# A change to a kernel

A Trainium2 kernel in Tile for eight cores. Each change is traced through the code before it is run; then its result is given, and at the end why.

## The inputs

From the reference program:

~~~python
D_MODEL = 2048
BATCH = 1
SEQ = 512
DEPTH = 1
D_MIX = D_MODEL
D_LRU = D_MIX // 2
D_RWKV = D_MIX - D_LRU
LRU_HEADS = 4
LRU_HEAD_DIM = D_LRU // LRU_HEADS
CONV_WIDTH = 4
LRU_C = 8.0
RWKV_HEAD_DIM = 64
RWKV_HEADS = D_RWKV // RWKV_HEAD_DIM
W_LORA = 64
A_LORA = 64
G_LORA = 160
RWKV_PROJ_W = 3 * D_RWKV + W_LORA + A_LORA + G_LORA
IN_W = 2 * D_LRU + RWKV_PROJ_W
D_FF = -(-8 * D_MODEL // (3 * 256)) * 256
N_MOD = 6
RMS_EPS = 1e-6
GN_EPS = 64e-5
L2_EPS = 1e-12
kernel_name = "hybrid_rglru_rwkv7_adaln_layer"
_IN_SPLITS = [D_LRU, 2 * D_LRU]
_RWKV_SPLITS = [int(s) for s in np.cumsum([D_RWKV, D_RWKV, D_RWKV, W_LORA, A_LORA])]
_first_inputs = setup_float32
~~~

The reference program's inputs, by name, type and shape, before any split over the cores:

~~~text
x: bfloat16 [1, 512, 2048]
c: bfloat16 [1, 2048]
w_ada: bfloat16 [1, 2048, 12288]
b_ada: bfloat16 [1, 12288]
norm_mix_g: bfloat16 [1, 2048]
w_in: bfloat16 [1, 2048, 5408]
conv_w: bfloat16 [1, 4, 1024]
conv_b: bfloat16 [1, 1024]
lru_wa: bfloat16 [1, 4, 256, 256]
lru_ba: bfloat16 [1, 1024]
lru_wx: bfloat16 [1, 4, 256, 256]
lru_bx: bfloat16 [1, 1024]
lru_lambda: bfloat16 [1, 1024]
rwkv_mu: bfloat16 [1, 3360]
rwkv_w0: bfloat16 [1, 1024]
rwkv_w2: bfloat16 [1, 64, 1024]
rwkv_a0: bfloat16 [1, 1024]
rwkv_a2: bfloat16 [1, 64, 1024]
rwkv_g2: bfloat16 [1, 160, 1024]
rwkv_k_k: bfloat16 [1, 1024]
rwkv_k_a: bfloat16 [1, 1024]
rwkv_r_k: bfloat16 [1, 16, 64]
rwkv_ln_g: bfloat16 [1, 1024]
rwkv_ln_b: bfloat16 [1, 1024]
w_out: bfloat16 [1, 2048, 2048]
norm_ffn_g: bfloat16 [1, 2048]
w_gu: bfloat16 [1, 2048, 11264]
w_down: bfloat16 [1, 5632, 2048]
final_norm_g: bfloat16 [2048]
~~~

## The kernel

This version passes the check below. Parts that the changes do not touch are left out, as marked.

~~~python
import concourse.bass as bass
from concourse import mybir
BF = mybir.dt.bfloat16
F32 = mybir.dt.float32
ACT = mybir.ActivationFunctionType
OP = mybir.AluOpType
AX = mybir.AxisListType
R8 = ("core_a", "core_b", "hbm")
GRP = [list(range(8))]
P = 128
T = 512
EXPM = -0.6065306597126334
K = 1024
def input_shard_spec():
    row = (None, R8)
    return {
        "norm_mix_g": row, "norm_ffn_g": row, "final_norm_g": (R8,),
        "conv_b": row, "lru_ba": row, "lru_bx": row, "lru_lambda": row,
        "rwkv_w0": row, "rwkv_a0": row, "rwkv_k_k": row, "rwkv_k_a": row,
        "rwkv_ln_g": row, "rwkv_ln_b": row,
        "conv_w": (None, None, R8), "rwkv_r_k": (None, R8, None),
        "rwkv_w2": (None, None, R8), "rwkv_a2": (None, None, R8), "rwkv_g2": (None, None, R8),
# ... lines 23 to 26 left out
def bc(ap, shape):
    return ap.broadcast_to(shape)
def kernel(tc, ins, outs):
    nc = tc.nc
    v, s, g, pe, sy = nc.vector, nc.scalar, nc.gpsimd, nc.tensor, nc.sync
    ds = bass.ds
# ... lines 33 to 36 left out
    ):
        EN = mybir.EngineType
# ... lines 39 to 41 left out
        def B(i, shape=None, dt=F32):
            cnt[0] += 1
            return psp.tile(shape or [P, 512], dt, name=f"b{i}_{cnt[0]}", offset=i * 2 * K)
        def L(shape, dt, name, off):
            return big.tile(shape, dt, name=name, offset=int(off * K))
        xnA = L([P, 8, 16, 64], BF, "xnA", 0)
        wam = L([P, 16, 2, 256], BF, "wam", 16)
# ... lines 49 to 55 left out
        wr = L([P, 16, P], BF, "wr", 77.5)
        wv = L([P, 16, P], BF, "wv", 81.5)
        wlru = L([P, 16, P], BF, "wlru", 85.5)
        wgt = L([P, 16, P], BF, "wgt", 89.5)
        ya = L([P, 8, T], BF, "ya", 94)
        yb = L([P, 8, T], BF, "yb", 102)
        u_all = L([P, 8, T], BF, "u_all", 110)
        wout = L([P, 16, 256], BF, "wout", 118)
        lo_all = L([P, 3, 8, 64], BF, "lo_all", 126)
        idf = cst.tile([P, P], F32, name="idf")
        idb = cst.tile([P, P], BF, name="idb")
        nidb = cst.tile([P, P], BF, name="nidb")
        bdb = cst.tile([P, P], BF, name="bdb")
        cent = cst.tile([P, P], BF, name="cent")
        bd64 = cst.tile([P, P], BF, name="bd64")
        onb = cst.tile([P, P], BF, name="onb")
        onf = cst.tile([P, P], F32, name="onf")
        mk2 = cst.tile([P, 2, P], BF, name="mk2")
        mkn = cst.tile([P, P], BF, name="mkn")
# ... lines 75 to 80 left out
        pid = nc.partition_id()
        DEP = mybir.DependencyInfo(mybir.DependencyClass.Sync, mybir.DependencyReason.DATA)
# ... lines 83 to 85 left out
        def ld(dst, src, after=(), depth=3):
            i = sy.dma_start(out=dst, in_=src)
            for a_ in after:
                tc.add_manual_dep(raw(i), iname(a_), DEP, reason="order")
            if len(lds) >= depth:
                tc.add_manual_dep(raw(i), iname(lds[-depth]), DEP, reason="throttle")
            lds.append(i)
            return i
        def ldt(dst, src, **kw):
            return sy.dma_start(out=dst, in_=src)
        tokt = cst.tile([1, 16], F32, name="tokt")
        ntok = [0]
        def token():
            i = g.memset(tokt[:, ntok[0]:ntok[0] + 1], 0.0)
            ntok[0] += 1
            return i
        cT = cst.tile([P, 16], BF, name="cT")
        sy.dma_start(out=cT[:], in_=ins["c"][0].rearrange("(p k) -> p k", k=16))
        nrow = cst.tile([4, P], BF, name="nrow")
# ... lines 105 to 110 left out
        brow = cst.tile([6, 256], BF, name="brow")
        sy.dma_start(out=brow[:], in_=ins["b_ada"][0].rearrange("(m c) -> m c", m=6)[:, ds(pid * 256, 256)])
        xin = ins["x"][0].rearrange("(a p) f -> p a f", p=P)
        row2 = cst.tile([14, P], BF, name="row2")
# ... lines 115 to 121 left out
        win = ins["w_in"][0].rearrange("(k p) c -> p k c", p=P)
        def wload(w_, o_, after=(), n=2):
            e_ = 16 // n
            for q in range(n):
                ld(w_[:, q * e_:(q + 1) * e_], win[:, q * e_:(q + 1) * e_, ds(pid * P + o_, P)], after)
        w2p = cst.tile([P, P], BF, name="w2p")
        a2p = cst.tile([P, P], BF, name="a2p")
        g2a = cst.tile([P, P], BF, name="g2a")
        g2b = cst.tile([P, P], BF, name="g2b")
        row3 = cst.tile([7, P], BF, name="row3")
        wa_ = cst.tile([P, 2, P], BF, name="wa_")
        wx_ = cst.tile([P, 2, P], BF, name="wx_")
        xown = cst.tile([P, 4, 256], BF, name="xown")
        fgb = cst.tile([P, 256], BF, name="fgb")
        gfb = cst.tile([P, 256], BF, name="gfb_b")
# ... lines 137 to 146 left out
        mAK = cst.tile([P, 2, 64], BF, name="mAK")
        mAB = cst.tile([P, 2, 64], BF, name="mAB")
        mPN = cst.tile([P, 64], BF, name="mPN")
        id2 = cst.tile([P, 64], BF, name="id2")
# ... lines 151 to 157 left out
        gne = cst.tile([P, 1], F32, name="gne")
        rme = cst.tile([P, 1], F32, name="rme")
        v.memset(gne[:], 64e-5)
        v.memset(rme[:], 1e-6)
        nhf = cst.tile([P, 1], F32, name="nhf")
        v.memset(nhf[:], -0.5)
        gsa = cst.tile([P, 8, 2, 2], F32, name="gsa")
        shfa = cst.tile([P, 8, 2], BF, name="shfa")
        lo_s = cst.tile([P, 3, 64], BF, name="lo_s")
        cc1 = tc.collective(replica_groups=GRP, shared_outs=[xnA[:], gsa[:], lo_all[:], u_all[:], ya[:], shfa[:], yb[:]], sems=9)
        cc = cc1.__enter__()
        sem = list(cc.sems)
        def bcast(cx, dst, src, pat, sm):
            inc = cx.remote_dma_broadcast_einops(dst, src, remote_sem=sm, repeat=pat)
            cx.wait_inc(sm, inc, acquire=[dst])
        cs = cst.tile([P, 16], BF, name="cs")
        s.activation(cs[:], cT[:], ACT.Silu)
        s.preload_act_table_set("sigmoid_and_others")
        ssq = cst.tile([64, 2], F32, name="ssq")
        rsx = cst.tile([64, 1], F32, name="rsx")
# ... lines 178 to 193 left out
        col1 = cst.tile([P, 16], F32, name="col1")
# ... lines 195 to 203 left out
        mod4 = cst.tile([P, 2, 2], F32, name="mod4")
        v.tensor_tensor(mod4[:], pa[:, 0:4].rearrange("p (m t) -> p m t", m=2), bada[:, 0:2], OP.add)
        gs = cst.tile([P, 2, 2], F32, name="gs")
# ... lines 207 to 210 left out
        t0 = token()
        cc.wait_inc(sem[5], xinc[0], acquire=[xnA[:, :, 0:8]])
        cc.wait_inc(sem[0], ginc, acquire=[gsa[:]])
        cc.wait_inc(sem[8], xinc[1], acquire=[xnA[:, :, 8:16]])
        for q in range(2):
            ld(wlo[:, 8 * q:8 * q + 8], win[:, 8 * q:8 * q + 8, 5120:5408], (t0,))
# ... lines 217 to 219 left out
        for k in range(16):
            G_ = gsa[:, k // 2, 0, k % 2:k % 2 + 1]
            S_ = gsa[:, k // 2, 1, k % 2:k % 2 + 1]
# ... lines 223 to 230 left out
        def h1(n):
            return rec.tile([P, T], BF, tag="h1", bufs=10, name=n)
        def R_(shape, dt, n):
            return rec.tile(shape, dt, name=n)
        def l2(n):
            return rec.tile([P, T], F32, tag="l2", bufs=5, name=n)
        prf = cst.tile([P, 24], F32, name="prf")
# ... lines 238 to 240 left out
        omu = cst.tile([P, 6], F32, name="omu")
        v.tensor_scalar(omu[:], prf[:, 0:6], -1.0, 1.0, OP.mult, OP.add)
        ka1 = cst.tile([P, 1], F32, name="ka1")
        v.tensor_scalar(ka1[:], prf[:, 7:8], -1.0, 1.0, OP.mult, OP.add)
        def pc(i):
            return prf[:, i:i + 1]
        MU, KK, KA, W0, A0, CW, CB, BA, BX, LAM, LNG, LNB, RKP = 0, 6, 7, 8, 9, 10, 14, 15, 16, 17, 18, 19, 20
        def proj(w_, p_, ks):
            for k in ks:
                pe.matmul(p_[:], lhsT=w_[:, k], rhs=hT[:, k, 2:514], start=k == 0, stop=k == 15)
        def mix(src, i, out, tmp):
            s.activation(tmp[:], src[:], ACT.Identity, scale=omu[:, i:i + 1])
            v.tensor_copy(out[:, 0:1], tmp[:, 0:1])
            v.scalar_tensor_tensor(out[:, 1:T], src[:, 0:T - 1], pc(MU + i), tmp[:, 1:T], OP.mult, OP.add)
        mixA = L([P, T], F32, "mixA", 35)
        mixB = L([P, T], F32, "mixB", 37)
# ... lines 257 to 262 left out
        E3p = R_([P, 8, 66], BF, "E3p")
        v.memset(E3p[:, :, 0:1], 1.0)
        v.tensor_copy(hown[:], hT[:, :, ds(pid * 64 + 1, 65)])
        plo = B(0)
        plo3 = plo[:, 0:195].rearrange("p (i t) -> p i t", i=3)
        for i, o_ in enumerate((0, 128, 160)):
            for k in range(16):
                pe.matmul(plo[:, i * 65:i * 65 + 65], lhsT=wlo[:, k, o_:o_ + P], rhs=hown[:, k], start=k == 0, stop=k == 15)
# ... lines 271 to 279 left out
        t1k = token()
        pk = B(1)
        proj(wk, pk, range(16))
        fq = []
        def fill(n):
            for _ in range(n):
                if fq:
                    fq.pop(0)()
        def bg(w_, p_):
            for k in range(16):
                fq.append(lambda k=k: proj(w_, p_, (k,)))
        for q in range(2):
            ld(wv[:, 8 * q:8 * q + 8], win[:, 8 * q:8 * q + 8, ds(pid * P + 4096, P)], (t1k,) if q else ())
        ldt(g2a[:], ins["rwkv_g2"][0][0:128], depth=4)
        ldt(g2b[96:128], ins["rwkv_g2"][0][128:160], depth=5)
        wload(wlru, 0)
        for i, n in enumerate(("conv_b", "lru_ba", "lru_bx", "lru_lambda")):
            ldt(row3[i:i + 1], ins[n][0:1], depth=4 + i)
        ldt(row3[4:5], ins["rwkv_ln_g"][0:1], depth=4)
        ldt(row3[5:6], ins["rwkv_ln_b"][0:1], depth=4)
        ldt(row3[6:7], ins["rwkv_r_k"][0].rearrange("h k -> (h k)").unsqueeze(0), depth=4)
        wload(wr, 2048)
        wload(wgt, 1024)
        ldt(wa_[:], ins["lru_wa"][0, 0].rearrange("(k p) c -> p k c", p=P), depth=4)
        ldt(wx_[:], ins["lru_wx"][0, 0].rearrange("(k p) c -> p k c", p=P), depth=4)
        pv = B(4)
        proj(wv, pv, range(8))
        km = h1("km")
        mix(pk, 1, km, mixA)
        kkr = L([P, T], BF, "kkr", 46)
        v.tensor_scalar(kkr[:], km[:], pc(KK), None, OP.mult)
        sq = L([P, T], BF, "sq", 47)
        v.tensor_tensor(sq[:], kkr[:], kkr[:], OP.mult)
        lo_f = [lo_all[:, i].rearrange("p r t -> p (r t)") for i in range(3)]
        pw, pav = B(2), B(3)
        psq = B(5)
        pe.matmul(psq[:], lhsT=bdb[:], rhs=sq[:], start=True, stop=True)
        pe.matmul(pw[:], lhsT=w2p[:], rhs=lo_f[0], start=True, stop=True)
        pe.matmul(pav[:], lhsT=a2p[:], rhs=lo_f[0], start=True, stop=True)
        s.activation(sw[:], pw[:], ACT.Sigmoid, bias=pc(W0))
        av = h1("av")
        s.activation(av[:], pav[:], ACT.Sigmoid, bias=pc(A0))
        s.preload_act_table_set("natural_log_exp_and_others")
        v.tensor_tensor_scan(Gp[:], cm[:], sw[:], 0.0, OP.mult, OP.add)
        v.tensor_scalar(rn[:], psq[:], 1e-24, None, OP.max)
        s.activation(rn[:], rn[:], ACT.Ln)
        s.activation(rn[:], rn[:], ACT.Exp, scale=-0.5)
        E2 = h1("E2")
        s.activation(E3p[:, :, 1:65], Gp[:].rearrange("p (c t) -> p c t", t=64), ACT.Exp, scale=EXPM)
# ... lines 329 to 331 left out
        c8 = lambda t_: t_[:].rearrange("p (c t) -> p c t", t=64)
        al = h1("al")
        v.tensor_tensor(al[:], kkr[:], rn[:], OP.mult)
        ar = R_([P, 2, 8, 64], BF, "ar")
# ... lines 336 to 339 left out
        kp = h1("kp")
# ... lines 341 to 344 left out
        def low(n):
            return tc.high_priority(offset=-n)
        vm = R_([P, T], BF, "vm")
        proj(wv, pv, range(8, 16))
        mix(pv, 2, vm, mixA)
        pg = B(6)
        gT = R_([P, T], BF, "gT")
        pe.matmul(pg[:], lhsT=g2a[:], rhs=lo_f[1], start=True, stop=False)
        pe.matmul(pg[:], lhsT=g2b[:], rhs=lo_f[2], start=False, stop=True)
        s.copy(gT[:], pg[:])
        AB1 = R_([P, 2, 4, 64], BF, "AB1")
        AK = R_([P, 2, 2, 4, 64], BF, "AK")
        def rot(n):
            return rec.tile([P, 2, 4, 64], BF, tag=n, bufs=2, name=n)
        def tsl(c):
            return slice(c * 64, c * 64 + 64)
        hsl = [slice(0, 64), slice(64, 128)]
        m4 = lambda m_: bc(m_.unsqueeze(1).unsqueeze(1), [P, 2, 4, 64])
        pp4 = lambda p_, w: p_[:, :, w * 256:w * 256 + 256].rearrange("p h (j t) -> p h j t", j=4)
        pPP = B(2, [P, 2, 512])
        PN, PT0 = rot("PN"), R_([P, 2, 4, 64], BF, "PT0")
        def pair(dst, w, lf, rf):
            for j in range(4):
                for a in range(2):
                    c = 2 * j + a
                    for h in range(2):
                        pe.matmul(dst[hsl[a], h, w * 256 + j * 64:w * 256 + j * 64 + 64], lhsT=lf(h, c), rhs=rf(h, c), start=True, stop=True)
        f_al = lambda h, c: ar[hsl[h], 0, c]
        f_rr = lambda h, c: ar[hsl[h], 1, c]
        f_bh = lambda h, c: bh[hsl[h], tsl(c)]
        f_kh = lambda h, c: kh[hsl[h], tsl(c)]
        pair(pPP, 0, f_al, f_bh)
        pair(pPP, 1, f_bh, f_al)
        v.tensor_tensor(PN[:], pp4(pPP, 0), m4(mPN[:]), OP.mult)
        v.tensor_tensor(PT0[:], pp4(pPP, 1), m4(mAB[:, 0]), OP.mult)
        TTb = rot("TTb")
        v.tensor_tensor(TTb[:], PT0[:], m4(id2[:]), OP.add)
        pAK0 = B(0, [P, 2, 512])
        pair(pAK0, 0, f_kh, f_al)
        plru, pr3, pgt, pr = B(7), B(5), B(5), B(6)
        pe.matmul(pr3[:, 0:7], lhsT=row3[:], rhs=idb[0:7, 0:7], start=True, stop=True)
        v.tensor_copy(prf[:, 14:21], pr3[:, 0:7])
        hb = cst.tile([P, 2], F32, name="hb")
        v.tensor_scalar(hb[:], prf[:, 15:17], 0.5, None, OP.mult)
        bg(wlru, plru)
        bg(wr, pr)
        bg(wgt, pgt)
        uf = l2("uf")
        ub = h1("ub")
        rk, rm, gl = h1("rk"), h1("rm"), R_([P, T], BF, "gl")
        rkb = cst.tile([P, P], BF, name="rkb")
        g.tensor_scalar(rkb[:], bdb[:], pc(RKP), None, OP.mult)
        g.tensor_scalar(gl[:], gT[:], pc(LNG), 0.0, OP.mult, OP.add)
        def conv():
            v.tensor_scalar(uf[:], plru[:], pc(CW + 3), pc(CB), OP.mult, OP.add)
            for k in range(3):
                d = 3 - k
                v.scalar_tensor_tensor(uf[:, d:T], plru[:, 0:T - d], pc(CW + k), uf[:, d:T], OP.mult, OP.add)
        vt = R_([P, 4, P], BF, "vt")
        btok = R_([P, 4, P], BF, "btok")
        ktok = R_([P, 4, P], BF, "ktok")
        RA = R_([P, 4, 2, 2, 64], BF, "RA")
        fill(6)
        pTT = B(2, [P, 512])
        pe.matmul(pTT[:], lhsT=idb[:], rhs=TTb[:].rearrange("p h j t -> p (h j t)"), start=True, stop=True, skip_group_check=True)
        PT = PT0
        for st in range(1, 6):
# ... lines 412 to 418 left out
            if pPt is not None:
                for h in range(2):
                    for j in range(4):
                        o_ = slice((h * 4 + j) * 64, (h * 4 + j) * 64 + 64)
                        for a in range(2):
                            pe.matmul(pPt[hsl[a], o_], lhsT=PN[hsl[a], h, j], rhs=PT[hsl[a], h, j], start=True, stop=True)
            fill((5, 5, 3, 3, 3)[st - 1])
            nPN = rot("PN")
            v.tensor_copy(nPN[:].rearrange("p h j t -> p (h j t)"), pPn[:])
            PN = nPN
            if pPt is not None:
                nPT = rot("PT")
                s.copy(nPT[:].rearrange("p h j t -> p (h j t)"), pPt[:])
                PT = nPT
# ... lines 433 to 439 left out
            s.copy(TTb[:].rearrange("p h j t -> p (h j t)"), pTT[:])
            if st == 1:
                v.tensor_tensor(AK[:, 0], pp4(pAK0, 0), m4(mAK[:, 0]), OP.mult)
                pbt = B(0)
                for j in range(4):
                    pe.matmul(pbt[:, j * P:(j + 1) * P], lhsT=vm[:, j * P:(j + 1) * P], rhs=cent[:], start=True, stop=True)
                s.copy(vt[:].rearrange("p j x -> p (j x)"), pbt[:])
                pbt = B(1)
                for j in range(4):
                    pe.matmul(pbt[:, j * P:(j + 1) * P], lhsT=ar[:, 0, 2 * j:2 * j + 2].rearrange("p c t -> p (c t)"), rhs=idb[:],
                              start=True, stop=True)
                v.tensor_copy(RA[:, :, :, 0], pbt[:].rearrange("p (j h x) -> p j h x", j=4, h=2))
            if st == 2:
                pbt = B(0)
                for j in range(4):
                    pe.matmul(pbt[:, j * P:(j + 1) * P], lhsT=bh[:, j * P:(j + 1) * P], rhs=nidb[:], start=True, stop=True)
                s.copy(btok[:].rearrange("p j x -> p (j x)"), pbt[:])
                lt = cst.tile([P, 8], F32, name="lt")
# ... lines 458 to 469 left out
                v.tensor_tensor(lt[:, 6:7], lt[:, 6:7], lt[:, 3:4], OP.add)
                v.tensor_scalar(lt[:, 7:8], lt[:, 6:7], -8.0, None, OP.mult)
                v.tensor_scalar(lt[:, 6:7], lt[:, 6:7], -4.0, None, OP.mult)
                conv()
                g.tensor_copy(ub[:], uf[:])
                uinc = cc.remote_dma_broadcast_einops(u_all[:], ub[:], remote_sem=sem[2], repeat="R p t -> S p R t")
                tu_ = token()
            if st == 3:
                pbt = B(0)
                for j in range(4):
                    pe.matmul(pbt[:, j * P:(j + 1) * P], lhsT=kh[:, j * P:(j + 1) * P], rhs=idb[:], start=True, stop=True)
                s.copy(ktok[:].rearrange("p j x -> p (j x)"), pbt[:])
                pak = B(1)
                for j in range(4):
                    for h in range(2):
                        o_ = slice((j * 2 + h) * 64, (j * 2 + h) * 64 + 64)
                        for a in range(2):
                            pe.matmul(pak[hsl[a], o_], lhsT=AK[hsl[a], 0, h, j], rhs=vt[hsl[a], j, h * 64:h * 64 + 64], start=True, stop=True)
                v.tensor_copy(RA[:, :, :, 1], pak[:].rearrange("p (j h x) -> p j h x", j=4, h=2))
            if st == 4:
                cc.wait_inc(sem[2], uinc, acquire=[u_all[:]])
                s.preload_act_table_set("gelu_apprx_tanh_and_others")
        wo_in = ins["w_out"][0].rearrange("(k p) c -> p k c", p=P)
        ld(wout[:, 0:8], wo_in[:, 0:8], (tu_,))
        for m in range(3):
            for q in range(2):
# ... lines 496 to 507 left out
        for gi in range(2):
            (s.copy if gi == 0 else v.tensor_copy)(
                Xb[:, 2 * gi:2 * gi + 2].rearrange("p j h w x -> p j h (w x)"), pX[:, 2 * gi:2 * gi + 2])
        fill(8)
        pMN = B(0, [P, 2, 2, 4, 64])
        MT = R_([P, 4, 2, 64], BF, "MT")
        ND = R_([P, 4, 2, 64], F32, "ND")
        RT = R_([P, 4, 2, 64], BF, "RT")
        for j in range(4):
            for h in range(2):
                for a in range(2):
                    W_, XV = Xb[hsl[a], j, h, 0], Xb[hsl[a], j, h, 1]
# ... lines 520 to 522 left out
                    pe.matmul(pMN[hsl[h], a, 1, j], lhsT=bk, rhs=XV, start=True, stop=False)
                    pe.matmul(pMN[hsl[h], a, 1, j], lhsT=kk_, rhs=vv, start=False, stop=True)
        fill(4)
        e4 = eG[:].rearrange("p (j a) -> p a j", a=2)
        ja = lambda t_: t_[:].rearrange("p j a x -> p a j x")
        s.copy(ja(MT), pMN[:, :, 0])
        v.tensor_tensor(ja(ND), pMN[:, :, 1], bc(e4.unsqueeze(3), [P, 2, 4, 64]), OP.mult)
        mix(pr, 0, rm, mixB)
        v.tensor_tensor(ar[:, 1], c8(rm), E3p[:, :, 1:65], OP.mult)
        g.tensor_tensor(rk[:], rm[:], kp[:], OP.mult)
        NDc = ND[:].rearrange("p j a x -> p (j a) x")
        MTc = MT[:].rearrange("p j a x -> p (j a) x")
        RTc = RT[:].rearrange("p j a x -> p (j a) x")
        Sb = rec.tile([P, 64], BF, tag="Sb", bufs=8, name="Sb")
        v.tensor_copy(Sb[:], NDc[:, 0])
        DD = cst.tile([P, 8], F32, name="DD")
        v.tensor_tensor(DD[:, 0:7], eG[:, 0:7], eG[:, 1:8], OP.mult)
        def ft(n):
            return rec.tile([P, 64], F32, tag=n, bufs=2, name=n)
        qD = ft("qD")
        v.scalar_tensor_tensor(qD[:], NDc[:, 0], eG[:, 1:2], NDc[:, 1], OP.mult, OP.add)
        Sbs = [None, Sb]
        for c in range(1, 7):
            pS = B(2 + c % 2)
            if c > 1:
                fill(2)
            for h in range(2):
                pe.matmul(pS[hsl[h], 0:64], lhsT=MTc[hsl[h], c], rhs=Sb[hsl[h]], start=True, stop=True)
            Sb = rec.tile([P, 64], BF, tag="Sb", bufs=8, name="Sb")
            Sbs.append(Sb)
# ... lines 553 to 556 left out
            if c < 6:
                qD = ft("qD")
                v.scalar_tensor_tensor(qD[:], pS[:, 0:64], DD[:, c:c + 1], ee[:], OP.mult, OP.add)
            if c == 2:
                pP1 = B(6, [P, 2, 512])
                pair(pP1, 0, f_bh, f_rr)
                pair(pP1, 1, f_kh, f_rr)
                v.tensor_tensor(AB1[:], pp4(pP1, 0), m4(mAB[:, 1]), OP.mult)
                pRT = B(0, [P, 2, 512])
                for j in range(4):
                    for h in range(2):
                        for a in range(2):
                            pe.matmul(pRT[hsl[h], a, j * 64:j * 64 + 64], lhsT=Xb[hsl[a], j, h, 0], rhs=AB1[hsl[a], h, j], start=True, stop=True)
                v.tensor_tensor(ja(RT), pRT[:, :, 0:256].rearrange("p a (j t) -> p a j t", j=4),
                                ar[:, 1].rearrange("p (j a) t -> p a j t", a=2), OP.add)
                v.tensor_tensor(AK[:, 1], pp4(pP1, 1), m4(mAK[:, 1]), OP.mult)
        fill(100)
        ysq = h1("ysq")
        rs = R_([P, T], F32, "rs")
        t1 = R_([P, T], F32, "t1")
        ybo = R_([P, T], BF, "ybo")
        bvg = R_([P, T], F32, "bvg")
        pY = B(6, [P, 2, 512])
        def ylocal():
            for j in range(4):
                js = slice(j * 64, j * 64 + 64)
                for h in range(2):
                    for a in range(2):
                        pe.matmul(pY[hsl[h], a, js], lhsT=vt[hsl[a], j, hsl[h]], rhs=AK[hsl[a], 1, h, j],
                                  start=j == 0, stop=False, skip_group_check=True)
                        pe.matmul(pY[hsl[h], a, js], lhsT=Xb[hsl[a], j, h, 1], rhs=AB1[hsl[a], h, j],
                                  start=False, stop=False, skip_group_check=True)
            fence.append(v.tensor_copy(fsc[:], pY[:, 1, 255:256]))
        fence = []
        fsc = cst.tile([P, 1], F32, name="fsc")
        def ystate(cs_):
            for c in cs_:
                a, j = c % 2, c // 2
                for h in range(2):
                    i_ = pe.matmul(pY[hsl[h], a, j * 64:j * 64 + 64], lhsT=Sbs[c][hsl[h]], rhs=RTc[hsl[h], c], start=False,
                                   stop=True, skip_group_check=True)
                    tc.add_manual_dep(raw(i_), iname(fence[0]), DEP, reason="row tiles share a bank")
        def gn(hf):
            hs = slice(hf * 256, hf * 256 + 256)
            yv = pY[:, :, hf * 128:hf * 128 + 128].rearrange("p a (j t) -> p j a t", t=64)
            r4 = lambda t_: t_[:, hs].rearrange("p (j a t) -> p j a t", a=2, t=64)
            s.activation(r4(ysq), yv, ACT.Square)
            pvr = B(1 - hf)
            pe.matmul(pvr[:, 0:256], lhsT=bd64[:], rhs=ysq[:, hs], start=True, stop=True)
            v.tensor_tensor(r4(t1), yv, r4(gl), OP.mult)
            s.activation(rs[:, hs], pvr[:, 0:256], ACT.Ln, bias=gne[:])
            s.activation(rs[:, hs], rs[:, hs], ACT.Exp, scale=-0.5)
            v.tensor_tensor(t1[:, hs], t1[:, hs], rs[:, hs], OP.mult)
            v.tensor_tensor(ybo[:, hs], t1[:, hs], bvg[:, hs], OP.add)
        up = R_([P, 2, T], BF, "up")
        v.tensor_copy(up[:], u_all[:, ds((pid // 2) * 2, 2)])
        pgr, pgi = B(4), B(5)
        for k in range(2):
            pe.matmul(pgr[:], lhsT=wa_[:, k], rhs=up[:, k], start=k == 0, stop=k == 1)
        ge = h1("ge")
        rg, ig, aa, m2 = l2("rg"), l2("ig"), l2("aa"), l2("m2")
        s.activation(rg[:], pgr[:], ACT.Tanh, bias=hb[:, 0:1], scale=0.5)
        s.activation(ge[:], pgt[:], ACT.Gelu_apprx_tanh)
        for k in range(2):
            pe.matmul(pgi[:], lhsT=wx_[:, k], rhs=up[:, k], start=k == 0, stop=k == 1)
        s.activation(ig[:], pgi[:], ACT.Tanh, bias=hb[:, 1:2], scale=0.5)
        s.preload_act_table_set("natural_log_exp_and_others")
        s.activation(m2[:], rg[:], ACT.Exp, scale=lt[:, 7:8], bias=lt[:, 7:8])
        s.activation(aa[:], rg[:], ACT.Exp, scale=lt[:, 6:7], bias=lt[:, 6:7])
        g.tensor_scalar(ig[:], ig[:], 1.0, 0.5, OP.add, OP.mult)
        v.tensor_scalar(m2[:], m2[:], 1.0, -1e-38, OP.subtract, OP.min)
        g.tensor_tensor(ig[:], ig[:], uf[:], OP.mult)
        s.activation(m2[:], m2[:], ACT.Ln, scale=-1.0)
        s.activation(m2[:], m2[:], ACT.Exp, scale=0.5)
        with low(100):
            pbo = B(0)
            pe.matmul(pbo[:], lhsT=rkb[:], rhs=rk[:], start=True, stop=True)
            v.tensor_tensor(bvg[:], pbo[:], vm[:], OP.mult)
            v.scalar_tensor_tensor(bvg[:], bvg[:], pc(LNB), gT[:], OP.add, OP.mult)
        v.memset(m2[:, 0:1], 1.0)
        v.tensor_tensor(ig[:], ig[:], m2[:], OP.mult)
        v.tensor_tensor_scan(rg[:], aa[:], ig[:], 0.0, OP.mult, OP.add)
        yao = R_([P, T], BF, "yao")
# ... lines 640 to 643 left out
        sends = []
        def send(dst, src, sm):
            sends.append((sm, cc.remote_dma_broadcast_einops(dst, src, remote_sem=sm, repeat="R p t -> S p R t"), dst))
        send(yb[:, :, 0:256], ybo[:, 0:256], sem[6])
        send(ya[:], yao[:], sem[3])
        ystate(range(4, 8))
        pm = B(2)
        for m in range(3):
            for t in range(2):
                for k in range(16):
                    pe.matmul(pm[:, m * 2 + t:m * 2 + t + 1], lhsT=wa2[:, k, m, t * P:(t + 1) * P], rhs=cs[:, k:k + 1],
                              start=k == 0, stop=k == 15)
        mod6 = cst.tile([P, 3, 2], F32, name="mod6")
        v.tensor_tensor(mod6[:], pm[:, 0:6].rearrange("p (m t) -> p m t", m=3), bada[:, 2:5], OP.add)
        shf = cst.tile([P, 2], BF, name="shf")
        v.tensor_copy(shf[:], mod6[:, 1])
        Gf = cst.tile([P, 2], F32, name="Gf")
        v.scalar_tensor_tensor(Gf[:], mod6[:, 2], 1.0, gfn, OP.add, OP.mult)
        gn(1)
        send(yb[:, :, 256:512], ybo[:, 256:512], sem[7])
        send(shfa[:], shf[:], sem[4])
        for i in (1, 0, 2, 3):
            cc.wait_inc(sends[i][0], sends[i][1], acquire=[sends[i][2]])
        cc1.__exit__(None, None, None)
        wguA = L([P, 16, 4, P], BF, "wguA", 32)
        wguB = L([P, 16, 7, P], BF, "wguB", 64.5)
        guin = ins["w_gu"][0].rearrange("(k p) c -> p k c", p=P)
        def gload(dst, o_, n):
            for q in range(2):
                src = guin[:, 8 * q:8 * q + 8, ds(pid * 704 + o_, n)]
                ld(dst[:, 8 * q:8 * q + 8], src if n <= P else src.rearrange("p k (m c) -> p k m c", c=P))
        UP = 5632
        gload(wguA[:, :, 0, 0:64], 640, 64)
        gload(wguA[:, :, 0, 64:128], UP + 640, 64)
        gload(wguA[:, :, 1:3], 0, 256)
        gload(wguA[:, :, 3], UP, P)
# ... lines 680 to 684 left out
        def gw(m, k):
            return wguA[:, k, m] if m < 4 else wguB[:, k, m - 4]
# ... lines 687 to 691 left out
        ssg = cst.tile([8, T], F32, name="ssg")
        ssl = cst.tile([1, T], F32, name="ssl")
        cz = tc.collective(replica_groups=GRP, shared_outs=[z_all[:, :, :, 2:514], ssg[:]], sems=4)
        cc = cz.__enter__()
        sem = list(cc.sems)
# ... lines 697 to 700 left out
        xoT = rec.tile([P, 2, 512], BF, name="xoT")
# ... lines 702 to 708 left out
        for hf in range(2):
# ... lines 710 to 737 left out
        act_all = ffn.tile([P, 8, 5, T], BF, name="act_all")
        act_h = ffn.tile([P, 9, T], BF, name="act_h")
        ca = tc.collective(replica_groups=GRP, shared_outs=[act_all[:], act_h[:]], sems=2)
        cc = ca.__enter__()
        sem = list(cc.sems)
        shb = cst.tile([P, 11], F32, name="shb")
        banks = [(6, 7), (2, 3), (4, 5)]
        bi = [0]
        def ftile(dt, n, bufs=2):
            return ffn.tile([P, 256], dt, tag=n, bufs=bufs, name=n)
        def rstd(h2):
            hs2 = slice(h2 * 256, h2 * 256 + 256)
            prs = B(h2)
            pe.matmul(prs[:, 0:256], lhsT=onf[0:8], rhs=ssg[0:8, hs2], start=True, stop=True)
            s.preload_act_table_set("natural_log_exp_and_others")
            s.activation(rsb[:, hs2], prs[:, 0:256], ACT.Ln, scale=1.0 / 2048, bias=rme[:])
            s.activation(rsb[:, hs2], rsb[:, hs2], ACT.Exp, scale=-0.5)
        def gu(m, hf, bk):
            p_ = B(bk)
            r_ = slice(1, 258) if hf == 0 else slice(258, 514)
            n = 257 if hf == 0 else 256
            for k in range(16):
                pe.matmul(p_[:, 0:n], lhsT=gw(m, k), rhs=z_all[:, k // 2, k % 2, r_], start=k == 0, stop=k == 15)
            if hf == 0:
                s.copy(shb[:, m:m + 1], p_[:, 0:1])
                return p_[:, 1:257]
            return p_[:, 0:256]
        for hf in range(2):
            hs = slice(hf * 256, hf * 256 + 256)
            inc = 0
            for i in range(6):
# ... lines 769 to 784 left out
                if hf == 0 and i == 5:
# ... lines 786 to 788 left out
                    gfc = cst.tile([P, 256], F32, name="gfc")
# ... lines 790 to 804 left out
                else:
                    v.tensor_tensor(tu[:], up_, rsb[:, hs], OP.mult)
                    v.scalar_tensor_tensor(ac[:], tu[:], ub_, sg[:], OP.add, OP.mult)
                    inc += cc.remote_dma_broadcast_einops(act_all[:, :, i - 1, hs], ac[:], remote_sem=sem[hf],
                                                          repeat="R p t -> S p R t")
            cc.wait_inc(sem[hf], inc, acquire=[act_all[:, :, :, hs], act_h[:, :, hs]])
        ca.__exit__(None, None, None)
        for t in range(2):
# ... lines 813 to 819 left out
        cc = cf.__enter__()
        sem = list(cc.sems)
# ... lines 822 to 826 left out
        for q in range(4):
# ... lines 828 to 836 left out
            x3 = ffn.tile([P, 256], F32, tag="x3", bufs=2, name="x3")
            v.tensor_tensor(x3[:], pd[:, 0:256], gfc[:], OP.mult)
            v.tensor_tensor(x3[:], x3[:], x2k[:, q], OP.add)
            pay = ffn.tile([P, 129], F32, tag="pay", bufs=2, name="pay")
            jk = ffn.tile([P, 256], BF, tag="jk", bufs=2, name="jk")
# ... lines 842 to 844 left out
            sr = ffn.tile([P, 1], F32, tag="sr", bufs=2, name="sr")
# ... lines 846 to 861 left out
~~~

## The check

Each version is built for the chip and then run in the instruction-level simulator with its race detector on. The run must end, and the outputs must be finite and agree with the reference within bounds. A version can fail by a data race, a semaphore race, a deadlock, NaN or inf, wrong values, a read of memory that it has not written, or a refusal by the build. The simulator fills memory that was never written with NaN and refuses most reads of bytes that still belong to an earlier tile. Tile gives a tile its slot at its first write; tiles of one tag take their slots in the order in which the code first writes them, while other ready work may be reordered; a deadlock over slots is found when the kernel is built. The race detector takes semaphore waits and drains, with what follows from them, as order. Queue order serves between TensorE's matmuls and transposes, except in the row-tile case below; on another engine it does not order a compute instruction's write after an earlier compute instruction's read, whatever the distance. It also counts as data races, when nothing orders them, two engines on one PSUM bank and 32-partition quadrant, reads included; two matmuls from different row tiles of one tiling mode into one bank and quadrant; and two Pool instructions in which different Q7 cores both read or both write the same 16 partitions, the cores being counted from each operand's start partition. A wait on an engine's compute instruction covers its earlier compute instructions. Most reads of SBUF or PSUM bytes last written under another tensor's name are refused, padding included.

## Change 1, to the kernel above

~~~diff
--- before.py
+++ after.py
@@ -263,6 +263,11 @@
         E3p = R_([P, 8, 66], BF, "E3p")
         v.memset(E3p[:, :, 0:1], 1.0)
         v.tensor_copy(hown[:], hT[:, :, ds(pid * 64 + 1, 65)])
+        def warm(n, bank, rhs):
+            pdm = B(bank)
+            for _ in range(n):
+                pe.matmul(pdm[:], lhsT=onb[:], rhs=rhs, start=True, stop=True)
+        warm(20, 5, wam[:, 0].rearrange("p m c -> p (m c)"))
         plo = B(0)
         plo3 = plo[:, 0:195].rearrange("p (i t) -> p i t", i=3)
         for i, o_ in enumerate((0, 128, 160)):
@@ -289,38 +294,39 @@
             for k in range(16):
                 fq.append(lambda k=k: proj(w_, p_, (k,)))
         for q in range(2):
-            ld(wv[:, 8 * q:8 * q + 8], win[:, 8 * q:8 * q + 8, ds(pid * P + 4096, P)], (t1k,) if q else ())
-        ldt(g2a[:], ins["rwkv_g2"][0][0:128], depth=4)
-        ldt(g2b[96:128], ins["rwkv_g2"][0][128:160], depth=5)
-        wload(wlru, 0)
+            ld(wlru[:, 8 * q:8 * q + 8], win[:, 8 * q:8 * q + 8, ds(pid * P, P)], (t1k,) if q else ())
         for i, n in enumerate(("conv_b", "lru_ba", "lru_bx", "lru_lambda")):
-            ldt(row3[i:i + 1], ins[n][0:1], depth=4 + i)
-        ldt(row3[4:5], ins["rwkv_ln_g"][0:1], depth=4)
-        ldt(row3[5:6], ins["rwkv_ln_b"][0:1], depth=4)
-        ldt(row3[6:7], ins["rwkv_r_k"][0].rearrange("h k -> (h k)").unsqueeze(0), depth=4)
+            ldt(row3[i:i + 1], ins[n][0:1])
+        ldt(row3[4:5], ins["rwkv_ln_g"][0:1])
+        ldt(row3[5:6], ins["rwkv_ln_b"][0:1])
+        ldt(row3[6:7], ins["rwkv_r_k"][0].rearrange("h k -> (h k)").unsqueeze(0))
+        ldt(g2a[:], ins["rwkv_g2"][0][0:128])
+        ldt(g2b[96:128], ins["rwkv_g2"][0][128:160])
+        wload(wv, 4096)
         wload(wr, 2048)
         wload(wgt, 1024)
-        ldt(wa_[:], ins["lru_wa"][0, 0].rearrange("(k p) c -> p k c", p=P), depth=4)
-        ldt(wx_[:], ins["lru_wx"][0, 0].rearrange("(k p) c -> p k c", p=P), depth=4)
-        pv = B(4)
-        proj(wv, pv, range(8))
+        ldt(wa_[:], ins["lru_wa"][0, 0].rearrange("(k p) c -> p k c", p=P))
+        ldt(wx_[:], ins["lru_wx"][0, 0].rearrange("(k p) c -> p k c", p=P))
+        lo_f = [lo_all[:, i].rearrange("p r t -> p (r t)") for i in range(3)]
+        pw, pav = B(2), B(3)
         km = h1("km")
         mix(pk, 1, km, mixA)
-        kkr = L([P, T], BF, "kkr", 46)
-        v.tensor_scalar(kkr[:], km[:], pc(KK), None, OP.mult)
-        sq = L([P, T], BF, "sq", 47)
-        v.tensor_tensor(sq[:], kkr[:], kkr[:], OP.mult)
-        lo_f = [lo_all[:, i].rearrange("p r t -> p (r t)") for i in range(3)]
-        pw, pav = B(2), B(3)
-        psq = B(5)
-        pe.matmul(psq[:], lhsT=bdb[:], rhs=sq[:], start=True, stop=True)
         pe.matmul(pw[:], lhsT=w2p[:], rhs=lo_f[0], start=True, stop=True)
         pe.matmul(pav[:], lhsT=a2p[:], rhs=lo_f[0], start=True, stop=True)
         s.activation(sw[:], pw[:], ACT.Sigmoid, bias=pc(W0))
         av = h1("av")
         s.activation(av[:], pav[:], ACT.Sigmoid, bias=pc(A0))
+        plru = B(7)
+        proj(wlru, plru, range(8))
+        kkr = L([P, T], BF, "kkr", 46)
+        sq = L([P, T], BF, "sq", 47)
+        s.activation(sq[:], km[:], ACT.Square, scale=pc(KK))
         s.preload_act_table_set("natural_log_exp_and_others")
         v.tensor_tensor_scan(Gp[:], cm[:], sw[:], 0.0, OP.mult, OP.add)
+        v.tensor_scalar(kkr[:], km[:], pc(KK), None, OP.mult)
+        psq = B(5)
+        pe.matmul(psq[:], lhsT=bdb[:], rhs=sq[:], start=True, stop=True)
+        proj(wlru, plru, range(8, 16))
         v.tensor_scalar(rn[:], psq[:], 1e-24, None, OP.max)
         s.activation(rn[:], rn[:], ACT.Ln)
         s.activation(rn[:], rn[:], ACT.Exp, scale=-0.5)
@@ -345,13 +351,21 @@
         def low(n):
             return tc.high_priority(offset=-n)
         vm = R_([P, T], BF, "vm")
-        proj(wv, pv, range(8, 16))
-        mix(pv, 2, vm, mixA)
+        pv, pgt, pr = B(5), B(7), B(6)
+        bg(wv, pv)
+        bg(wr, pr)
+        bg(wgt, pgt)
         pg = B(6)
         gT = R_([P, T], BF, "gT")
         pe.matmul(pg[:], lhsT=g2a[:], rhs=lo_f[1], start=True, stop=False)
         pe.matmul(pg[:], lhsT=g2b[:], rhs=lo_f[2], start=False, stop=True)
         s.copy(gT[:], pg[:])
+        pr3 = B(4)
+        pe.matmul(pr3[:, 0:7], lhsT=row3[:], rhs=idb[0:7, 0:7], start=True, stop=True)
+        v.tensor_copy(prf[:, 14:21], pr3[:, 0:7])
+        hb = cst.tile([P, 2], F32, name="hb")
+        v.tensor_scalar(hb[:], prf[:, 15:17], 0.5, None, OP.mult)
+        fill(4)
         AB1 = R_([P, 2, 4, 64], BF, "AB1")
         AK = R_([P, 2, 2, 4, 64], BF, "AK")
         def rot(n):
@@ -373,22 +387,14 @@
         f_rr = lambda h, c: ar[hsl[h], 1, c]
         f_bh = lambda h, c: bh[hsl[h], tsl(c)]
         f_kh = lambda h, c: kh[hsl[h], tsl(c)]
+        pair(pPP, 1, f_bh, f_al)
         pair(pPP, 0, f_al, f_bh)
-        pair(pPP, 1, f_bh, f_al)
+        v.tensor_tensor(PT0[:], pp4(pPP, 1), m4(mAB[:, 0]), OP.mult)
         v.tensor_tensor(PN[:], pp4(pPP, 0), m4(mPN[:]), OP.mult)
-        v.tensor_tensor(PT0[:], pp4(pPP, 1), m4(mAB[:, 0]), OP.mult)
         TTb = rot("TTb")
         v.tensor_tensor(TTb[:], PT0[:], m4(id2[:]), OP.add)
         pAK0 = B(0, [P, 2, 512])
         pair(pAK0, 0, f_kh, f_al)
-        plru, pr3, pgt, pr = B(7), B(5), B(5), B(6)
-        pe.matmul(pr3[:, 0:7], lhsT=row3[:], rhs=idb[0:7, 0:7], start=True, stop=True)
-        v.tensor_copy(prf[:, 14:21], pr3[:, 0:7])
-        hb = cst.tile([P, 2], F32, name="hb")
-        v.tensor_scalar(hb[:], prf[:, 15:17], 0.5, None, OP.mult)
-        bg(wlru, plru)
-        bg(wr, pr)
-        bg(wgt, pgt)
         uf = l2("uf")
         ub = h1("ub")
         rk, rm, gl = h1("rk"), h1("rm"), R_([P, T], BF, "gl")
@@ -404,7 +410,7 @@
         btok = R_([P, 4, P], BF, "btok")
         ktok = R_([P, 4, P], BF, "ktok")
         RA = R_([P, 4, 2, 2, 64], BF, "RA")
-        fill(6)
+        fill(3)
         pTT = B(2, [P, 512])
         pe.matmul(pTT[:], lhsT=idb[:], rhs=TTb[:].rearrange("p h j t -> p (h j t)"), start=True, stop=True, skip_group_check=True)
         PT = PT0
@@ -422,7 +428,7 @@
                         o_ = slice((h * 4 + j) * 64, (h * 4 + j) * 64 + 64)
                         for a in range(2):
                             pe.matmul(pPt[hsl[a], o_], lhsT=PN[hsl[a], h, j], rhs=PT[hsl[a], h, j], start=True, stop=True)
-            fill((5, 5, 3, 3, 3)[st - 1])
+            fill((5, 4, 4, 4, 4)[st - 1])
             nPN = rot("PN")
             v.tensor_copy(nPN[:].rearrange("p h j t -> p (h j t)"), pPn[:])
             PN = nPN
@@ -440,16 +446,17 @@
             s.copy(TTb[:].rearrange("p h j t -> p (h j t)"), pTT[:])
             if st == 1:
                 v.tensor_tensor(AK[:, 0], pp4(pAK0, 0), m4(mAK[:, 0]), OP.mult)
-                pbt = B(0)
-                for j in range(4):
-                    pe.matmul(pbt[:, j * P:(j + 1) * P], lhsT=vm[:, j * P:(j + 1) * P], rhs=cent[:], start=True, stop=True)
-                s.copy(vt[:].rearrange("p j x -> p (j x)"), pbt[:])
                 pbt = B(1)
                 for j in range(4):
                     pe.matmul(pbt[:, j * P:(j + 1) * P], lhsT=ar[:, 0, 2 * j:2 * j + 2].rearrange("p c t -> p (c t)"), rhs=idb[:],
                               start=True, stop=True)
                 v.tensor_copy(RA[:, :, :, 0], pbt[:].rearrange("p (j h x) -> p j h x", j=4, h=2))
+                conv()
+                g.tensor_copy(ub[:], uf[:])
+                uinc = cc.remote_dma_broadcast_einops(u_all[:], ub[:], remote_sem=sem[2], repeat="R p t -> S p R t")
+                tu_ = token()
             if st == 2:
+                mix(pv, 2, vm, mixA)
                 pbt = B(0)
                 for j in range(4):
                     pe.matmul(pbt[:, j * P:(j + 1) * P], lhsT=bh[:, j * P:(j + 1) * P], rhs=nidb[:], start=True, stop=True)
@@ -470,25 +477,23 @@
                 v.tensor_tensor(lt[:, 6:7], lt[:, 6:7], lt[:, 3:4], OP.add)
                 v.tensor_scalar(lt[:, 7:8], lt[:, 6:7], -8.0, None, OP.mult)
                 v.tensor_scalar(lt[:, 6:7], lt[:, 6:7], -4.0, None, OP.mult)
-                conv()
-                g.tensor_copy(ub[:], uf[:])
-                uinc = cc.remote_dma_broadcast_einops(u_all[:], ub[:], remote_sem=sem[2], repeat="R p t -> S p R t")
-                tu_ = token()
             if st == 3:
+                pbt = B(1)
+                for j in range(4):
+                    pe.matmul(pbt[:, j * P:(j + 1) * P], lhsT=vm[:, j * P:(j + 1) * P], rhs=cent[:], start=True, stop=True)
+                s.copy(vt[:].rearrange("p j x -> p (j x)"), pbt[:])
                 pbt = B(0)
                 for j in range(4):
                     pe.matmul(pbt[:, j * P:(j + 1) * P], lhsT=kh[:, j * P:(j + 1) * P], rhs=idb[:], start=True, stop=True)
                 s.copy(ktok[:].rearrange("p j x -> p (j x)"), pbt[:])
-                pak = B(1)
+            if st == 4:
+                pak = B(0)
                 for j in range(4):
                     for h in range(2):
                         o_ = slice((j * 2 + h) * 64, (j * 2 + h) * 64 + 64)
                         for a in range(2):
                             pe.matmul(pak[hsl[a], o_], lhsT=AK[hsl[a], 0, h, j], rhs=vt[hsl[a], j, h * 64:h * 64 + 64], start=True, stop=True)
                 v.tensor_copy(RA[:, :, :, 1], pak[:].rearrange("p (j h x) -> p j h x", j=4, h=2))
-            if st == 4:
-                cc.wait_inc(sem[2], uinc, acquire=[u_all[:]])
-                s.preload_act_table_set("gelu_apprx_tanh_and_others")
         wo_in = ins["w_out"][0].rearrange("(k p) c -> p k c", p=P)
         ld(wout[:, 0:8], wo_in[:, 0:8], (tu_,))
         for m in range(3):
@@ -508,7 +513,8 @@
         for gi in range(2):
             (s.copy if gi == 0 else v.tensor_copy)(
                 Xb[:, 2 * gi:2 * gi + 2].rearrange("p j h w x -> p j h (w x)"), pX[:, 2 * gi:2 * gi + 2])
-        fill(8)
+        s.preload_act_table_set("exp_and_others")
+        fill(5)
         pMN = B(0, [P, 2, 2, 4, 64])
         MT = R_([P, 4, 2, 64], BF, "MT")
         ND = R_([P, 4, 2, 64], F32, "ND")
@@ -523,13 +529,35 @@
                     pe.matmul(pMN[hsl[h], a, 1, j], lhsT=bk, rhs=XV, start=True, stop=False)
                     pe.matmul(pMN[hsl[h], a, 1, j], lhsT=kk_, rhs=vv, start=False, stop=True)
         fill(4)
+        cc.wait_inc(sem[2], uinc, acquire=[u_all[:]])
         e4 = eG[:].rearrange("p (j a) -> p a j", a=2)
         ja = lambda t_: t_[:].rearrange("p j a x -> p a j x")
         s.copy(ja(MT), pMN[:, :, 0])
         v.tensor_tensor(ja(ND), pMN[:, :, 1], bc(e4.unsqueeze(3), [P, 2, 4, 64]), OP.mult)
-        mix(pr, 0, rm, mixB)
-        v.tensor_tensor(ar[:, 1], c8(rm), E3p[:, :, 1:65], OP.mult)
-        g.tensor_tensor(rk[:], rm[:], kp[:], OP.mult)
+        up = R_([P, 2, T], BF, "up")
+        v.tensor_copy(up[:], u_all[:, ds((pid // 2) * 2, 2)])
+        pgr, pgi = B(4), B(3)
+        for p_, w_ in ((pgr, wa_), (pgi, wx_)):
+            for k in range(2):
+                pe.matmul(p_[:], lhsT=w_[:, k], rhs=up[:, k], start=k == 0, stop=k == 1)
+        ge = h1("ge")
+        rg, ig, aa, m2 = l2("rg"), l2("ig"), l2("aa"), l2("m2")
+        def lru1():
+            s.activation(rg[:], pgr[:], ACT.Tanh, bias=hb[:, 0:1], scale=0.5)
+            s.activation(ig[:], pgi[:], ACT.Tanh, bias=hb[:, 1:2], scale=0.5)
+            s.activation(m2[:], rg[:], ACT.Exp, scale=lt[:, 7:8], bias=lt[:, 7:8])
+            s.activation(aa[:], rg[:], ACT.Exp, scale=lt[:, 6:7], bias=lt[:, 6:7])
+            g.tensor_scalar(ig[:], ig[:], 1.0, 0.5, OP.add, OP.mult)
+            v.tensor_scalar(m2[:], m2[:], 1.0, -1e-38, OP.subtract, OP.min)
+            g.tensor_tensor(ig[:], ig[:], uf[:], OP.mult)
+            s.preload_act_table_set("natural_log_exp_and_others")
+            s.activation(m2[:], m2[:], ACT.Ln, scale=-1.0)
+            s.activation(m2[:], m2[:], ACT.Exp, scale=0.5)
+            v.memset(m2[:, 0:1], 1.0)
+            s.preload_act_table_set("gelu_apprx_tanh_and_others")
+        def lru2():
+            s.activation(ge[:], pgt[:], ACT.Gelu_apprx_tanh)
+            s.preload_act_table_set("natural_log_exp_and_others")
         NDc = ND[:].rearrange("p j a x -> p (j a) x")
         MTc = MT[:].rearrange("p j a x -> p (j a) x")
         RTc = RT[:].rearrange("p j a x -> p (j a) x")
@@ -543,9 +571,9 @@
         v.scalar_tensor_tensor(qD[:], NDc[:, 0], eG[:, 1:2], NDc[:, 1], OP.mult, OP.add)
         Sbs = [None, Sb]
         for c in range(1, 7):
-            pS = B(2 + c % 2)
+            pS = psp.tile([P, 64], F32, name=f"pS{c}", offset=4 * K + (c % 2) * K)
             if c > 1:
-                fill(2)
+                fill((0, 0, 5, 2, 2, 2, 2)[c])
             for h in range(2):
                 pe.matmul(pS[hsl[h], 0:64], lhsT=MTc[hsl[h], c], rhs=Sb[hsl[h]], start=True, stop=True)
             Sb = rec.tile([P, 64], BF, tag="Sb", bufs=8, name="Sb")
@@ -557,26 +585,33 @@
             if c < 6:
                 qD = ft("qD")
                 v.scalar_tensor_tensor(qD[:], pS[:, 0:64], DD[:, c:c + 1], ee[:], OP.mult, OP.add)
+            if c == 1:
+                mix(pr, 0, rm, mixB)
+                v.tensor_tensor(ar[:, 1], c8(rm), E3p[:, :, 1:65], OP.mult)
+                g.tensor_tensor(rk[:], rm[:], kp[:], OP.mult)
+                lru1()
             if c == 2:
-                pP1 = B(6, [P, 2, 512])
+                pP1 = B(0, [P, 2, 512])
                 pair(pP1, 0, f_bh, f_rr)
                 pair(pP1, 1, f_kh, f_rr)
                 v.tensor_tensor(AB1[:], pp4(pP1, 0), m4(mAB[:, 1]), OP.mult)
-                pRT = B(0, [P, 2, 512])
+                v.tensor_tensor(AK[:, 1], pp4(pP1, 1), m4(mAK[:, 1]), OP.mult)
+            if c == 4:
+                pRT = B(5, [P, 2, 512])
                 for j in range(4):
                     for h in range(2):
                         for a in range(2):
                             pe.matmul(pRT[hsl[h], a, j * 64:j * 64 + 64], lhsT=Xb[hsl[a], j, h, 0], rhs=AB1[hsl[a], h, j], start=True, stop=True)
                 v.tensor_tensor(ja(RT), pRT[:, :, 0:256].rearrange("p a (j t) -> p a j t", j=4),
                                 ar[:, 1].rearrange("p (j a) t -> p a j t", a=2), OP.add)
-                v.tensor_tensor(AK[:, 1], pp4(pP1, 1), m4(mAK[:, 1]), OP.mult)
         fill(100)
+        lru2()
         ysq = h1("ysq")
         rs = R_([P, T], F32, "rs")
         t1 = R_([P, T], F32, "t1")
         ybo = R_([P, T], BF, "ybo")
         bvg = R_([P, T], F32, "bvg")
-        pY = B(6, [P, 2, 512])
+        pY = B(0, [P, 2, 512])
         def ylocal():
             for j in range(4):
                 js = slice(j * 64, j * 64 + 64)
@@ -601,39 +636,18 @@
             yv = pY[:, :, hf * 128:hf * 128 + 128].rearrange("p a (j t) -> p j a t", t=64)
             r4 = lambda t_: t_[:, hs].rearrange("p (j a t) -> p j a t", a=2, t=64)
             s.activation(r4(ysq), yv, ACT.Square)
-            pvr = B(1 - hf)
+            pvr = B(5 if hf == 0 else 2)
             pe.matmul(pvr[:, 0:256], lhsT=bd64[:], rhs=ysq[:, hs], start=True, stop=True)
             v.tensor_tensor(r4(t1), yv, r4(gl), OP.mult)
             s.activation(rs[:, hs], pvr[:, 0:256], ACT.Ln, bias=gne[:])
             s.activation(rs[:, hs], rs[:, hs], ACT.Exp, scale=-0.5)
             v.tensor_tensor(t1[:, hs], t1[:, hs], rs[:, hs], OP.mult)
             v.tensor_tensor(ybo[:, hs], t1[:, hs], bvg[:, hs], OP.add)
-        up = R_([P, 2, T], BF, "up")
-        v.tensor_copy(up[:], u_all[:, ds((pid // 2) * 2, 2)])
-        pgr, pgi = B(4), B(5)
-        for k in range(2):
-            pe.matmul(pgr[:], lhsT=wa_[:, k], rhs=up[:, k], start=k == 0, stop=k == 1)
-        ge = h1("ge")
-        rg, ig, aa, m2 = l2("rg"), l2("ig"), l2("aa"), l2("m2")
-        s.activation(rg[:], pgr[:], ACT.Tanh, bias=hb[:, 0:1], scale=0.5)
-        s.activation(ge[:], pgt[:], ACT.Gelu_apprx_tanh)
-        for k in range(2):
-            pe.matmul(pgi[:], lhsT=wx_[:, k], rhs=up[:, k], start=k == 0, stop=k == 1)
-        s.activation(ig[:], pgi[:], ACT.Tanh, bias=hb[:, 1:2], scale=0.5)
-        s.preload_act_table_set("natural_log_exp_and_others")
-        s.activation(m2[:], rg[:], ACT.Exp, scale=lt[:, 7:8], bias=lt[:, 7:8])
-        s.activation(aa[:], rg[:], ACT.Exp, scale=lt[:, 6:7], bias=lt[:, 6:7])
-        g.tensor_scalar(ig[:], ig[:], 1.0, 0.5, OP.add, OP.mult)
-        v.tensor_scalar(m2[:], m2[:], 1.0, -1e-38, OP.subtract, OP.min)
-        g.tensor_tensor(ig[:], ig[:], uf[:], OP.mult)
-        s.activation(m2[:], m2[:], ACT.Ln, scale=-1.0)
-        s.activation(m2[:], m2[:], ACT.Exp, scale=0.5)
         with low(100):
-            pbo = B(0)
+            pbo = B(6)
             pe.matmul(pbo[:], lhsT=rkb[:], rhs=rk[:], start=True, stop=True)
             v.tensor_tensor(bvg[:], pbo[:], vm[:], OP.mult)
             v.scalar_tensor_tensor(bvg[:], bvg[:], pc(LNB), gT[:], OP.add, OP.mult)
-        v.memset(m2[:, 0:1], 1.0)
         v.tensor_tensor(ig[:], ig[:], m2[:], OP.mult)
         v.tensor_tensor_scan(rg[:], aa[:], ig[:], 0.0, OP.mult, OP.add)
         yao = R_([P, T], BF, "yao")
@@ -646,21 +660,23 @@
             sends.append((sm, cc.remote_dma_broadcast_einops(dst, src, remote_sem=sm, repeat="R p t -> S p R t"), dst))
         send(yb[:, :, 0:256], ybo[:, 0:256], sem[6])
         send(ya[:], yao[:], sem[3])
+        ty = token()
         ystate(range(4, 8))
-        pm = B(2)
+        gn(1)
+        send(yb[:, :, 256:512], ybo[:, 256:512], sem[7])
+        pm = B(7)
         for m in range(3):
             for t in range(2):
                 for k in range(16):
                     pe.matmul(pm[:, m * 2 + t:m * 2 + t + 1], lhsT=wa2[:, k, m, t * P:(t + 1) * P], rhs=cs[:, k:k + 1],
                               start=k == 0, stop=k == 15)
+        warm(10, 6, vm[:])
         mod6 = cst.tile([P, 3, 2], F32, name="mod6")
         v.tensor_tensor(mod6[:], pm[:, 0:6].rearrange("p (m t) -> p m t", m=3), bada[:, 2:5], OP.add)
         shf = cst.tile([P, 2], BF, name="shf")
         v.tensor_copy(shf[:], mod6[:, 1])
         Gf = cst.tile([P, 2], F32, name="Gf")
         v.scalar_tensor_tensor(Gf[:], mod6[:, 2], 1.0, gfn, OP.add, OP.mult)
-        gn(1)
-        send(yb[:, :, 256:512], ybo[:, 256:512], sem[7])
         send(shfa[:], shf[:], sem[4])
         for i in (1, 0, 2, 3):
             cc.wait_inc(sends[i][0], sends[i][1], acquire=[sends[i][2]])
@@ -668,12 +684,12 @@
         wguA = L([P, 16, 4, P], BF, "wguA", 32)
         wguB = L([P, 16, 7, P], BF, "wguB", 64.5)
         guin = ins["w_gu"][0].rearrange("(k p) c -> p k c", p=P)
-        def gload(dst, o_, n):
+        def gload(dst, o_, n, after=()):
             for q in range(2):
                 src = guin[:, 8 * q:8 * q + 8, ds(pid * 704 + o_, n)]
-                ld(dst[:, 8 * q:8 * q + 8], src if n <= P else src.rearrange("p k (m c) -> p k m c", c=P))
+                ld(dst[:, 8 * q:8 * q + 8], src if n <= P else src.rearrange("p k (m c) -> p k m c", c=P), after, 2)
         UP = 5632
-        gload(wguA[:, :, 0, 0:64], 640, 64)
+        gload(wguA[:, :, 0, 0:64], 640, 64, (ty,))
         gload(wguA[:, :, 0, 64:128], UP + 640, 64)
         gload(wguA[:, :, 1:3], 0, 256)
         gload(wguA[:, :, 3], UP, P)
~~~

### Trace

1. The diff in order.
 - `warm(20, 5, wam…)`: matmuls into bank 5, never read.
 - Loads: `wlru` goes first, `wv` later; the `depth` arguments of `ldt` are dropped.
 - `sq` comes from ScalarE; `plru=B(7)` is projected early in two halves.
 - `pv,pgt,pr = B(5),B(7),B(6)` are queued as wv, wr, wgt; `pr3=B(4)`; the fills change.
 - The `PT0`/`PN` order is swapped.
 - `conv` and the `u_all` broadcast move to st 1, `mix(pv…)` to st 2, `vt` to st 3, `pak` to st 4.
 - The `sem[2]` wait moves from st 4 to after the `pMN` matmuls; `up` and the gate matmuls move ahead of the state loop; `pgi=B(3)`; `lru1`, `lru2` are added.
 - `pS` becomes a 64-column tile at 4K or 5K; `pP1=B(0)`, `pRT=B(5)`, `pY=B(0)`; `pvr` becomes 5 or 2, `pbo` 6, `pm` 7.
 - Token `ty`, `warm(10, 6, vm)`, and a token and depth for `gload`.

2. Is the first `warm` legal? `wam[:, 0]` is [P,2,256], flattened to 512 bf16 columns. `onb` is [P,P], and the output is 512 fp32, one bank. `wam` covers 16 to 32 KiB. The printed tiles written before this point that have visible offsets (`mixA` at 35, `mixB` at 37) lie outside it. The offsets in lines 49 to 55 and the writes of `wam` and `onb` are left out. A later overlapping write waits for this reader through Tile's release. `pdm` has no reader, and `psq=B(5)` comes after it on the same PE queue with full-array tiles.

3. Do background projections finish before their readers? The queue is wv 0–15, wr 16–31, wgt 32–47. `fill(4)` gives 4 and `fill(3)` gives 7. The st fills 5,4,4,4,4 give 12, 16, 20, 24, 28. `mix(pv, 2, vm, mixA)` sits in st 2 after that trip's fill, at exactly 16, so `pv` is complete. As a count on left-out lines: the old fills 6+5+5 reached exactly 16 at the old `conv`, so the printed fills account for that complete group. `fill(5)` gives 33 and `fill(4)` gives 37. `mix(pr…)` at c=1 needs 32 and has them. Then 5,2,2,2 (c=2 to 5) reach 46 at c=4 and 48 at c=5; `lru2` reads `pgt` after `fill(100)`. All three are complete.

4. Do the moved projections collide in PSUM? `plru` is in bank 7 and `conv()` reads it in st 1. The first write of `pgt` to bank 7 is item 32, in the `fill(5)` after the loop, so `conv` precedes it and Tile orders the reuse. `pr` first writes bank 6 at item 16, in st 3, after `s.copy(gT[:], pg[:])`. `pv` takes bank 5 after `psq` is read into `rn`. Each group has `start=k == 0` as the first matmul in its bank; interleaved groups use different banks, so no `first_mm` clears another group's bits.

5. Are the moved values written first? `conv` uses `pc(CB)`, column 14, written by `v.tensor_copy(prf[:, 14:21]…)` before the loop; columns 10–13 belong to left-out lines that the passing conv needed too, now earlier by one trip, after `prf` is already used by `mix(pk…)`. `vm` is written in st 2, `vt` in st 3, `pak` reads `vt` in st 4, and `RA[…,1]` is filled before pX. `AK[:,0]` comes from st 1. `lt` comes from st 2 and `lru1` runs at c=1. `tu_` is set in st 1, before the `ld(wout…)` that names it. These hold.

6. Does the exchange still wait? The broadcast into `u_all` increments `sem[2]`, and `cc.wait_inc(sem[2], uinc, acquire=[u_all[:]])` stands before `v.tensor_copy(up[:], u_all…)`. Semaphores 6, 3, 7, 4 keep one send each, and `sends` keeps its order because `gn(1)`'s send still precedes `shf`'s. Nothing else increments them in the printed lines.

7. Pool tags: `l2` holds five slots for `uf, rg, ig, m2, aa`, five printed first writes; left-out lines may add earlier users, already dead. In `h1`, first writes run `ub, rm, rk, ge, ysq`; the late `ge` and `ysq` reuse slots of early tiles such as `km` and `av`, whose printed readers have ended. No cycle is visible.

8. Activation sets: `exp_and_others` contains exp and tanh, as the Trainium skill's "ScalarE: Activation LUTs" lists. Ln and Exp follow under the natural-log set, gelu under its own. That page also says a missing function is normally caught by a load that the back end inserts. `lru1` computes sqrt(1−a²) by the same instructions, and `v.memset(m2[:, 0:1], 1.0)` still comes after Exp and before the product.

9. Can the two `pS` tiles collide? `offset=4 * K + (c % 2) * K` puts c=1 at 5120 and c=2 at 4096: both in bank 2. The next matmul needs `Sb`, while `v.scalar_tensor_tensor(qD[:], pS[:, 0:64]…)` reads the previous `pS` as well. The `Sb` write is in lines 553 to 556, left out. If `Sb` alone ordered PE, PE could write the bank during the `qD` read. "PSUM — Partial Sum Buffer" in the Trainium skill makes that a collision even at disjoint columns. However, Tile pads a PSUM tile to one bank: 5120–7168 and 4096–6144 then overlap. The second tile's first write waits for the first tile's release, which depends on every accessor, `qD` included. With that padding the suspicion closes.

10. Does that padding create a hang or stale read? 5120–7168 overlaps `pgi` at 6144–8192. `pS1` must then follow the `ig` Tanh in `lru1`, later in the code. That Tanh needs `pgi` and `hb`, nothing from `pS1`; ScalarE work may be scheduled while PE's `pS1` is blocked. No cycle, and `pgi` is not read after it.

11. Later banks: `pP1` in 0,1 follows the reads of `pMN`. `pRT` in 5,6 follows `mix(pv)` and `mix(pr)`, with row tile a in bank 5+a, so row tiles stay apart. `pY` in 0,1 follows both reads of `pP1`, and the existing `fence` dependency still parts `ylocal` from `ystate`. `pvr` 5 and 2, `pbo` 6 and `pm` 7 each follow printed readers; the second `warm` follows `pbo` in bank 6.

12. Loads: `ty` is an earlier Pool memset, so `gload`'s dependency points backwards; depth 2 names an earlier load. `ldt` ignores its keywords, so dropping them changes nothing.

13. Weighing: fill counts, values, semaphores and banks close. The riskiest access is the two `pS` halves of bank 2, closed by the padded overlap; a PSUM race there is the leading alternative if explicit offsets escape it. The forecast is a pass, with moderate confidence.

Verdict before the run: it passes the check (chance of passing: 62 in 100).

### Result

The version was refused by the build.

~~~text
AssertionError: offset=5120 for "pS1" in pool "ps" must be at least 0 and a multiple of 2048, the PSUM bank size
~~~

## Trying a fix

The message says that tile "pS1" of pool "ps" has offset 5120, while a PSUM offset must be a multiple of 2048. K is 1024, and the change's line `offset=4 * K + (c % 2) * K` gives 4096 + 1024 = 5120 for c=1, which is two and a half banks. Even c gives 4096, which is legal. The change meant to put both 64-column tiles in bank 2, since `pgi = B(3)` now holds bank 3 until `lru1()` reads it. A repair needs a whole-bank offset; leaving bank 3 alone also keeps `pS` off `pgi`. `B(2)` gives 4096 for every c. Returning to `B(2 + c % 2)` would place c=1 on `pgi`, whose Tanh is written after that tile's matmuls. No other printed PSUM offset has the slip, for `B` multiplies by 2 * K.

~~~diff
--- before.py
+++ after.py
@@ -572,5 +572,5 @@
         Sbs = [None, Sb]
         for c in range(1, 7):
-            pS = psp.tile([P, 64], F32, name=f"pS{c}", offset=4 * K + (c % 2) * K)
+            pS = B(2)
             if c > 1:
                 fill((0, 0, 5, 2, 2, 2, 2)[c])
~~~

Every offset is now a whole number of banks. Each `pS` waits for the last read of the previous one, the `qD` step included. That step needs nothing from the next `pS`, so no cycle arises, and PE and VectorE stay apart in bank 2. `pvr` takes the bank only after the loop. The refusal stopped the build early, so the later bank moves, the `h1` and `l2` slots and the left-out tiles are still untested; these are the main risk. Chance of passing: 72 in 100.

The patched version passed the check.

The run confirms that a whole-bank offset is accepted and that the moved banks, slots and waits pass the check together; none of those moves was tested alone, and the patched version was not run on a chip. The patch cures the fault. It gives up the two half-bank places; the old alternation of banks 2 and 3 had already been given up by the change. Odd trips from c=3 could take bank 3 again, since `lru1()` reads `pgi` at c=1; that is untested.

## Why change 1 failed

The deciding rule is that a PSUM tile placed by offset must start on a bank boundary. It comes from the build's message; the Trainium skill's page "PSUM — Partial Sum Buffer" gives the bank size, 2 KiB per partition. Before the change, `pS = B(2 + c % 2)` kept to the rule, because `B` places every tile at `offset=i * 2 * K`.

On a chip. The build refuses this version, so no program exists and nothing reaches a chip.

The trace in hindsight. Step 9 had the deciding number: "`offset=4 * K + (c % 2) * K` puts c=1 at 5120 and c=2 at 4096: both in bank 2." It tested only for a collision, and assumed that a tile may start in the middle of a bank and be padded to "5120–7168". Whether such an offset is legal was never asked. A tile padded to one whole bank from there would straddle banks 2 and 3, which should have raised that question.

Step 10 built on that placement and derived an overlap with `pgi` at 6144–8192. `pgi` does lie there, but the builder lets no `pS` tile start in mid-bank, so there is no such overlap; in the patched version `pS` stays in bank 2. Step 13 named the same place as the riskiest access, but closed it with the padded overlap and feared only a race. Apart from the refusal, step 2 counted `mixA` and `mixB` among the tiles written before the first `warm`; they are only declared there, and their first printed writes come later.

To carry over. When a change replaces a bank helper such as `B(i)` by a hand-written PSUM tile offset, compute the offset for the first trips and check that each is a multiple of 2048 before asking about collisions; tiles that are to take turns in one bank can each start at that bank's own offset.
